# A change to a kernel

A Trainium2 kernel in raw Bass. Each change is traced through the code before it is run; then its result is given, and at the end why.

## The inputs

From the reference program:

~~~python
D_MODEL = 1024
BATCH = 1
SEQ = 512
DEPTH = 2
M_HEADS = 4
M_HEAD_DIM = 256
M_WIDTH = M_HEADS * M_HEAD_DIM
M_CHUNK = 128
CONV_WIDTH = 5
ATT_SLOTS = 8
ATT_HEAD_DIM = 64
ATT_PATTERNS = ((128, 1), (512, 4), (2048, 16))
N_PATTERNS = 3
ATT_HEADS = ATT_SLOTS * N_PATTERNS
ATT_WIDTH = ATT_HEADS * ATT_HEAD_DIM
ATT_OUT = ATT_SLOTS * ATT_HEAD_DIM
D_FF = -(-8 * D_MODEL // (3 * 256)) * 256
DN_ALPHA = (2 * DEPTH) ** 0.25
DN_BETA = (8 * DEPTH) ** -0.25
LN_EPS = 1e-5
NEG = -1e30
IN_SECTIONS = (2 * M_WIDTH, M_WIDTH, M_WIDTH, 4 * M_HEADS, 3 * ATT_WIDTH, 2 * D_MODEL)
N_IN = sum(IN_SECTIONS)
HEAD_DIM = 64
EPS = 1e-6
LRU_WIDTH = D_MODEL // 2
LRU_BLOCKS = 8
LRU_BLOCK = LRU_WIDTH // LRU_BLOCKS
LRU_CONV = 4
LRU_C = 8.0
SB_HEADS = 8
SB_WIDTH = SB_HEADS * HEAD_DIM
Q_BLOCK = 128
N_EVEN_SPLITS = 5
SWA_HEADS = D_MODEL // HEAD_DIM
SWA_KV_HEADS = 4
SWA_GROUP = SWA_HEADS // SWA_KV_HEADS
WINDOW = 128
D_FF_2 = 2816
FFN_CONV = 3
N_EVEN = (DEPTH + 1) // 2
def setup_inputs(seed=0):
    out = dict(first_inputs(seed))
    for name, value in second_inputs(seed + 1).items():
        if name != "x":
            out[name + "_2"] = value
    return out
def setup_inputs(seed=0):
    import zlib
    import numpy as np
    out = dict(_drawn_inputs(seed))
    spreads = {}
    factors = {'conv_w': 5.983,
     'conv_b': 64.0,
     'gn_w': 8.0,
     'b_ada': 5.513,
     'norm_mix_g_2': 8.0,
     'norm_ffn_g_2': 7.621,
     'ev_conv_b_2': 4.595,
     'ev_ba_2': 8.0,
     'ev_bx_2': 8.0,
     'ev_qn_g_2': 8.0,
     'ev_kn_g_2': 21.799,
     'od_qn_g_2': 24.319,
     'od_kn_g_2': 28.196,
     'od_sinks_2': 64.0,
     'ffn_conv_b_2': 8.0}
    for name, (base, spread) in spreads.items():
        noise = np.random.default_rng([zlib.crc32(name.encode()), seed]).standard_normal(out[name].shape)
        drawn = base * np.exp(spread * noise) if base else spread * noise
        out[name] = __import__('jax').numpy.asarray(drawn.astype(out[name].dtype))
    for name, factor in factors.items():
        out[name] = (out[name] * factor).astype(out[name].dtype)
    return out
~~~

## The kernel

This version passes the check below. Parts that the changes do not touch are left out, as marked.

~~~python
from contextlib import ExitStack
import numpy as np
import concourse.bass as bass
from concourse import mybir
from concourse.alu_op_type import AluOpType as ALU
F32 = mybir.dt.float32
F32R = mybir.dt.float32r
ACT = mybir.ActivationFunctionType
AX = mybir.AxisListType
S = 512
D = 1024
NT = D // 128
FF = 2816
FT = FF // 128
ALPHA = float(4 ** 0.25)
# ... lines 16 to 23 left out
BASE = 16512
ARENA = BASE + 112 * KB + 256
# ... lines 26 to 60 left out
    at, plan = 0, {}
# ... lines 62 to 74 left out
    def bitcast(self, _):
        return self
# ... lines 77 to 85 left out
class Lane:
    def __init__(self, e, name, sems, count, at):
        self.e, self.name, self.sems, self.count, self.at, self.past = e, name, sems, count, at, {}
    def done(self, *keys, sem=None, by=1):
# ... lines 90 to 94 left out
        return self.sems.get(name), by
    def wait_ge(self, sem, n):
        if n > self.past.get(sem, 0):
            self.past[sem] = n
            self.e.wait_ge(self.sems.get(sem), n)
    def prior(self):
        return self.name, self.count.get(self.name, 0)
    def af(self, o, i, f, *keys, **k):
        return self.e.activation(o, i, f, **k).then_inc(*self.done(*keys))
    def cp(self, o, i, *keys):
        if self.name == "act":
            return self.e.activation(o, i, ACT.Copy).then_inc(*self.done(*keys))
        return self.e.tensor_copy(o, i).then_inc(*self.done(*keys))
    def tt(self, o, a, b, op, *keys):
        return self.e.tensor_tensor(o, a, b, op).then_inc(*self.done(*keys))
    def ts(self, o, a, s1, s2, op0, op1, *keys):
        if s2 is None:
            return self.e.tensor_scalar(o, a, s1, None, op0).then_inc(*self.done(*keys))
        return self.e.tensor_scalar(o, a, s1, s2, op0, op1).then_inc(*self.done(*keys))
    def stt(self, o, a, s, b, op0, op1, *keys):
        return self.e.scalar_tensor_tensor(out=o, in0=a, scalar=s, in1=b, op0=op0, op1=op1).then_inc(*self.done(*keys))
    def recip(self, o, i, *keys):
        return self.e.reciprocal(o, i).then_inc(*self.done(*keys))
    def red(self, o, i, op, *keys, **k):
        return self.e.tensor_reduce(o, i, AX.X, op, **k).then_inc(*self.done(*keys))
    def scan(self, o, a, b, init, op0, op1, *keys):
        return self.e.tensor_tensor_scan(o, a, b, init, op0, op1).then_inc(*self.done(*keys))
    def memset(self, o, x, *keys):
        return self.e.memset(o, x).then_inc(*self.done(*keys))
    def asel(self, o, op, fill, step, *keys):
        return self.e.affine_select(out=o, in_=o, compare_op=op, fill=fill, base=0, pattern=[[step, 128]],
                                    channel_multiplier=-step).then_inc(*self.done(*keys))
    def dma(self, o, i, sem, *keys):
        return self.e.dma_start(o, i).then_inc(*self.done(*keys, sem=sem, by=16))
    def mm(self, o, l, r, start, stop, *keys):
        m = self.e.matmul(o, l, r, start=start, stop=stop)
        return m.then_inc(*self.done(*keys)) if keys else m
    def tr(self, o, i, idn, *keys):
        m = self.e.transpose(o, i, idn)
        return m.then_inc(*self.done(*keys)) if keys else m
def program(nc, A, out, order):
# ... lines 136 to 142 left out
    def on(name, *key):
        return name, 0 if dry else known[name, key[0] if len(key) == 1 else key]
    def at(name, kb, shape, dt=F32, base=ARENA):
        if dry:
            return Null()
        n = names[name] = names.get(name, 0) + 1
        return nc.alloc_sbuf_tensor_at(f"{name}_{n}", list(shape), dt, offset=base + int(kb * KB))
    def ring(name, kb, n, width, dt=F32, base=ARENA):
        step = width * 4 / KB
        return [at(f"{name}{i}", kb + i * step, [128, width], dt, base) for i in range(n)]
# ... lines 153 to 155 left out
    H = at("H", 52, [128, NT, S], F32, BASE)
    UH = at("UH", 68, [128, NT, S], F32R, BASE)
    UL = at("UL", 84, [128, NT, S], F32R, BASE)
    CO = at("CO", 100, [128, NCONST], F32, BASE)
# ... lines 160 to 166 left out
    SM = at("SM", cb, [128, 160], F32, BASE)
    cb += 0.625
    ST = at("ST", cb, [128, 3, 2, 4, 8], F32, BASE)
# ... lines 170 to 172 left out
    EM = at("EM", cb, [128, 2, 4, 4], F32, BASE)
    cb += 0.125
    ACC = at("ACC", cb, [128, 512], F32, BASE)
    assert cb + 2 <= 112.25, cb
    ident = CO[:, C_ID:C_ID + 128]
    ones = CO[:, C_ONE:C_ONE + 128]
    tri = CO[:, C_TRI:C_TRI + 128]
    onec = CO[:, C_ONE:C_ONE + 1]
    CS = SM[:, 0:16]
# ... lines 182 to 188 stand in the diff
        a = plan[(name, i)][0] + j
        return VT[:, a:a + n]
    def ad(blk, j, t=0, n=8):
        return AD[:, blk, 8 * j + t:8 * j + t + n]
    PS = [Null()] * 8 if dry else [nc.psum_tensor(f"ps{i}", [128, 512], F32).__enter__() for i in range(8)]
    bank_out, turn = {}, {}
    LIN, LIN4, AUX, ADA = (0, 1), (0, 1, 2, 3), (4, 5, 6), (7,)
    def bank(p, group, key, *emptied_by):
        b = group[turn.get(group, 0) % len(group)]
        turn[group] = turn.get(group, 0) + 1
        for name, k in bank_out.get(b, ()):
            p.wait_ge(*on(name, k))
        bank_out[b] = emptied_by
        bank_of[key] = b
        return PS[b]
    def ps(key):
        return PS[bank_of.get(key, 0)]
# ... lines 206 to 222 left out
        split, name, lay, k0, kn, c0, cw = chunks[i]
# ... lines 224 to 244 left out
    def pool_split(g, upto):
        while fed["pool"] < min(upto, len(chunks)):
            i = fed["pool"]
            fed["pool"] += 1
            if not chunks[i][0]:
                continue
            q, n = split_slot(i), chunks[i][4] * chunks[i][6]
            g.wait_ge(*on("act", "hi", i))
            g.tt(los[q][:, 0:n], raws[i % NRAW][:, 0:n], his[q][:, 0:n].bitcast(F32), ALU.subtract, ("lo", i))
    def soon(*key):
        return lin_end[key] + 1 + AHEAD
    def pe_lin(p, jobs, KT, XH, XL, xw=None, group=LIN):
        banks = [bank(p, group, key, ev) for key, _, _, _, ev in jobs]
        for k0 in range(0, KT, 8):
            kn = min(8, KT - k0)
            cs = [take((True, name, lay, k0, kn, c0, 128)) for _, name, lay, c0, _ in jobs]
            for kt in range(kn):
                k = k0 + kt
                for job, i, o in zip(jobs, cs, banks):
# ... lines 264 to 267 left out
                    if xw:
                        p.wait_ge(*xw(k)[0])
# ... lines 270 to 273 left out
                    if xw:
                        p.wait_ge(*xw(k)[1])
# ... lines 276 to 280 left out
    def pe_rows(p, key, name, lay, c0, blocks, group, emptied_by, XH, XL, xw, between=None):
        banks = [bank(p, group, key + (i,), emptied_by[i]) for i in range(len(blocks))]
        for k0 in range(0, NT, 2):
# ... lines 284 to 286 left out
            for kt in range(2):
                k = k0 + kt
                wh, wl = (x[q][:, kt * 512:(kt + 1) * 512] for x in (his, los))
                if xw:
                    p.wait_ge(*xw(k)[0])
# ... lines 292 to 306 left out
    def pe_fill(p):
# ... lines 308 to 311 left out
        blk, q = unit_of(u)
# ... lines 313 to 319 left out
    def dve_fill(v):
# ... lines 321 to 324 left out
        blk, q = unit_of(u)
# ... lines 326 to 347 left out
    def wait_ada(v, blk, *js):
        for j in js:
            v.wait_ge(*on("dve", "ad", 12 * blk + 2 * j + 1))
# ... lines 351 to 354 left out
    def vec_loads(s, some, sem):
        for name, nr, n in some:
            for i in range(n):
                a, _ = plan[(name, i)]
# ... lines 359 to 393 left out
        for _ in range(20):
            pe_fill(p)
        for kt in range(NT):
# ... lines 397 to 401 left out
    def dve_start(v):
# ... lines 403 to 406 left out
        for n in range(20):
            dve_fill(v)
            b, part = divmod(n - 7, 3)
# ... lines 410 to 422 left out
            else:
                v.wait_ge(*on("act", "xs", b))
# ... lines 425 to 428 left out
        v.ts(S1, ad(0, 1), 1.0, None, ALU.add, None)
        v.wait_ge(*v.prior())
        sq = norm_tiles("n0")[0]
        for kt in range(NT + 1):
            if kt < NT:
                if kt > 1:
                    v.wait_ge(*on("act", "uh", "n0", kt - 2))
                    v.wait_ge(*on("dve", "ul", "n0", kt - 2))
                v.wait_ge(*on("pe", "xt", kt))
# ... lines 438 to 444 stand in the diff
            a.af(CS[:, 8 * i:8 * i + 8], vec(cn, 0, 0, 8), ACT.Silu, ("cs", i))
        for b in range(4):
            r = ncol[:, 4 + b:5 + b]
            a.wait_ge(*on("dve", "xc", b))
            a.af(sqt[:, :], X0[:, b, :], ACT.Square, ("xv", b), accum_out=r)
            a.wait_ge(*on("dve", "xe", b))
            a.af(r, r, ACT.Sqrt, ("xs", b))
        act_split(a, 16 + AHEAD)
        sq = norm_tiles("n0")[0]
        for kt in range(NT):
            a.wait_ge(*on("dve", "s", "n0", kt))
# ... lines 456 to 470 left out
    def dve_vectors(v):
# ... lines 472 to 481 left out
        for i, (vn, sc) in enumerate((("ev_qn_g_2", 0.125), ("ev_kn_g_2", 1.0),
                                      ("od_qn_g_2", 0.125), ("od_kn_g_2", 1.0))):
            v.ts(QG[:, i:i + 1], vec(vn, 0, 0, 1), sc, None, ALU.mult, None, "qg")
    def act_vectors(a):
        a.wait_ge(*on("dve", "c8a"))
        a.af(C8, C8, ACT.Exp)
        a.wait_ge(*a.prior())
        a.af(C8, C8, ACT.Ln, "c8b", bias=1.0)
    def dve_decay(v):
        v.wait_ge(*on("act", "c8b"))
# ... lines 492 to 674 stand in the diff
        o = bank(p, AUX, ("ot", kt), ("act", ("ot", kt)))
        p.wait_ge(*on("dve", "H", rid, kt))
        for b in range(4):
            p.tr(o[:, b * 128:(b + 1) * 128], H[:, kt, b * 128:(b + 1) * 128], ident, *([("ot", kt)] if b == 3 else []))
    def act_turned(a, rid, kt):
# ... lines 680 to 683 left out
        for kt in stores:
# ... lines 685 to 689 left out
    for _ in range(2):
# ... lines 691 to 713 left out
    def pe_attention(p, lay, nid):
# ... lines 715 to 727 left out
        for n in range(26):
# ... lines 729 to 747 left out
            if 0 < n < 25:
# ... lines 749 to 753 left out
                for half in range(len(jobs) // 4):
                    o = bank(p, A_TR, ("tr", lay, m, half), (copy_lane(m, half), ("pt", lay, m, half)))
                    for i in range(4):
                        b, c0, w, _ = jobs[4 * half + i]
# ... lines 758 to 792 left out
        for i, (_, m) in enumerate(v_blocks(g)):
# ... lines 794 to 798 left out
    def act_attention(a, lay, scaled):
# ... lines 800 to 820 left out
        for n in range(26):
# ... lines 822 to 832 left out
            if n < 24:
                h, sc, W = n % 8, T["sx"][n % 3], 256 if g == 0 else 128
                a.wait_ge(*on("dve", "mx", lay, n))
                for b in range(4):
                    a.af(sc[:, b * W:(b + 1) * W], sc[:, b * W:(b + 1) * W], ACT.Exp,
                         *([("ex", lay, n)] if b == 3 else []),
                         bias=ST[:, g, 0, b, h:h + 1], accum_out=ST[:, g, 1, b, h:h + 1])
            if n > 1 and n % 2:
# ... lines 841 to 845 left out
                    a.cp(d, o[:, :], ("NUM", lay, P))
                else:
                    a.cp(d.rearrange("p (m r) -> p r m", r=4), o[:, :].rearrange("p (r m) -> p r m", r=4),
# ... lines 849 to 856 stand in the diff
        for n in range(26):
            g, h = divmod(n, 8)
            if n % 8 == 5 and g < 2:
# ... lines 860 to 913 left out
            o = ps(("tt", lay, g, kd))
# ... lines 915 to 974 left out
    for _ in range(2):
# ... lines 976 to 1001 left out
    def pe_item(p, lay, x):
# ... lines 1003 to 1005 left out
        if x[0] == "mq":
            _, h, i = x
# ... lines 1008 to 1319 left out
    def pool_mlstm(g, lay):
# ... lines 1321 to 1327 left out
        for it in range(4):
            for sub in range(4):
                if m_items(it, sub):
                    pool_split(g, lin_end[m_item_key(lay, m_items(it, sub))] + AHEAD)
                if sub < 2:
                    for t in range(4 * sub, 4 * sub + 4):
                        sb, d = divmod(t, 2)
                        c0, c1, _ = span(d, sb)
# ... lines 1336 to 1350 left out
    gt = []
    for _ in range(2):
        gt.append(dict(YAH=at("YAH", 32, [128, NT, S], F32R), YAL=at("YAL", 48, [128, NT, S], F32R),
                       SH=at("SH", 16, [128, NT, S], F32R), SL=at("SL", 64, [128, NT, S], F32R), sg=ring("sg", 82, 6, 512)))
# ... lines 1355 to 1359 left out
        T, A = gt[lay], att[lay]
        def lin(key, name, c0, ev, KT, XH, XL, xw=None):
# ... lines 1362 to 1377 left out
    def xs(lay):
        return lambda k: (on("act", "sh", lay, k), on(even_lane(k), "sl", lay, k))
# ... lines 1380 to 1417 left out
    def dve_gating(v, lay):
        T = gt[lay]
        def times(key, gate, t):
            v.wait_ge(*on("act", *gate))
# ... lines 1422 to 1458 left out
    ff = []
    for f in range(4):
        ff.append(dict(GH=at("GH", 0, [128, FT, S], F32R), GL=at("GL", 44, [128, FT, S], F32R), sg=ring("fg", 88, 3, 512),
                       conv=f > 1, lay=f % 2, names=(("w1", "w3", "w2") if f < 2 else
                                                    ("ffn_w_gate_2", "ffn_w_up_2", "ffn_w_down_2"))))
    def xg(f):
        return lambda k: (on("act", "gh", f, k), on(even_lane(k), "gl", f, k))
    def pe_ffn(p, f, nid):
        T = ff[f]
        n1, n2, _ = T["names"]
# ... lines 1469 to 1479 left out
    def act_ffn(a, f, scaled):
        T = ff[f]
        for m in range(FT):
            s = T["sg"][m % 3][:, :]
            act_split(a, soon("f1", f, m))
            if T["conv"]:
                a.wait_ge(*on("dve", "ft", f, m))
                a.af(s, s, ACT.Silu, ("fs", f, m))
            else:
                if m > 2:
                    a.wait_ge(*on(even_lane(m - 3), "gl", f, m - 3))
                a.wait_ge(*on("pe", "f1", f, m))
                a.af(s, ps(("f1", f, m))[:, :], ACT.Silu, ("fs", f, m))
# ... lines 1493 to 1509 stand in the diff
                v.wait_ge(*on("pe", "f1", f, m))
                taps(v, s, ("f1", f, m), 3, 2, lambda k: vec("ffn_conv_w_2", T["lay"], 22 * k + m, 1),
                     vec("ffn_conv_b_2", T["lay"], m, 1), ("ft", f, m))
            if m and even_lane(m - 1) == "dve":
                lo_ffn(v, f, m - 1)
            dve_fill(v)
            v.wait_ge(*on("act", "fs", f, m))
            v.wait_ge(*on("pe", "f2", f, m))
            v.tt(s[:, :], s[:, :], ps(("f2", f, m))[:, :], ALU.mult, ("fm", f, m))
# ... lines 1519 to 1546 left out
    EV = dict(YH=at("YH", 0, [128, NT, S], F32R), YL=at("YL", 16, [128, NT, S], F32R), XR=at("XR", 32, [128, 4, S]),
              GR=at("GR", 40, [128, 4, S]), QK=at("QK", 48, [128, 8, S]), V=at("V", 64, [128, 4, 512]),
              BD=at("BD", 72, [128, 2, 4, 128]), RG=[at(f"RG{i}", 76 + 2 * i, [8, S]) for i in range(2)],
              tmp=ring("etmp", 82.125, 6, 512), sq=ring("esq", 24, 4, 512),
              zs=[at(f"zs{i}", (32, 37, 42, 72)[i], [128, 1280]) for i in range(4)],
              sp=[at(f"sp{i}", 77 + 5 * i, [128, 1280]) for i in range(3)])
# ... lines 1553 to 1558 left out
        def lin(key, c0, ev, xw=None):
# ... lines 1560 to 1624 left out
    def xy(k):
        return on("act", "eyh", k), on("dve", "eyl", k)
    def act_even(a):
# ... lines 1628 to 1658 left out
        def squares(w):
# ... lines 1660 to 1709 left out
                a.cp(EV["YH"][:, 4 + i, :], ps(("epv", i))[:, :], ("eyh", 4 + i))
# ... lines 1711 to 1745 left out
            v.tt(EV["YL"][:, i, :], lru_tiles(i)[2][:, :], EV["YH"][:, i, :].bitcast(F32), ALU.subtract, ("eyl", i))
# ... lines 1747 to 1793 left out
                v.tt(EV["YL"][:, 4 + i, :], ps(("epv", i))[:, :], EV["YH"][:, 4 + i, :].bitcast(F32), ALU.subtract,
                     ("eyl", 4 + i))
# ... lines 1796 to 1810 left out
    OD = dict(YH=at("OYH", 0, [128, NT, S], F32R), YL=at("OYL", 16, [128, NT, S], F32R), QT=at("QT", 32, [128, NT, S]),
              KT=at("KT", 48, [128, 2, 640]), V=at("OV", 53, [128, 4, 256]), MK=at("MK", 57, [128, 1024]),
              KD=at("KD", 61, [128, 4, 640]), sx=ring("ox", 71, 3, 1024), pt=ring("op", 83, 2, 1024), RG=at("ORG", 91, [8, S]),
              tmp=ring("otmp", 16, 4, 512))
# ... lines 1815 to 1817 left out
        def q(i, xw=None):
            pe_lin(p, [(("oq", i), "od_w_in_2", 0, 128 * i, ("act", ("oq", i)))], NT, UH, UL, None, LIN4)
        pe_lin(p, [(("ok", i), "od_w_in_2", 0, 1024 + 128 * i, ("act", ("ok", i))) for i in range(2)], NT, UH, UL, xu(nid), LIN4)
        cs = [take((True, "od_w_in_2", 0, 4 * i, 4, 1280, 256)) for i in range(2)]
# ... lines 1822 to 1886 left out
    def xo(k):
        return on("act", "oyh", k), on("dve", "oyl", k)
    def act_odd(a, after):
# ... lines 1890 to 1896 left out
            a.cp(T["KT"][:, i, 128:640], ps(("ok", i))[:, :], ("ok", i))
# ... lines 1898 to 1917 left out
        def squares(w):
# ... lines 1919 to 1948 left out
                a.cp(T["YH"][:, i, :], ps(("opv", i))[:, :], ("oyh", i))
# ... lines 1950 to 2003 left out
                v.tt(T["YL"][:, i, :], ps(("opv", i))[:, :], T["YH"][:, i, :].bitcast(F32), ALU.subtract, ("oyl", i))
# ... lines 2005 to 2013 left out
    def last(rid):
        return on("pe", (rid, NT - 1))
    def mod_of(nid):
        return {"n1": (0, 4, 3), "n2": (1, 1, 0), "n3": (1, 4, 3), "n5": (2, 1, 0), "n6": (2, 4, 3), "n7": (3, 1, 0),
                "n8": (3, 4, 3)}[nid]
    def tensor(e):
        p = Lane(e, "pe", sems, count, at_)
        pe_start(p)
        for lay in range(2):
            n = 2 * lay
# ... lines 2024 to 2044 stand in the diff
        for lay in range(2):
            n = 2 * lay
# ... lines 2047 to 2104 stand in the diff
        for lay in range(2):
            n = 2 * lay
# ... lines 2107 to 2136 stand in the diff
        for engine in (tensor, scalar, vector, gpsimd, sync):
            engine(Null())
        return {"at": at_, "chunks": chunks, "lin": lin_end, "bank": bank_of, "ada": ada_chunk, "names": list(count)}
    with ExitStack() as ctx:
# ... lines 2141 to 2159 left out
    arrays, A = {}, {}
# ... lines 2161 to 2164 left out
        A[name] = nc.dram_tensor(f"in_{name}", a.shape, _mybir.dt.from_np(a.dtype), kind="ExternalInput").ap()
# ... lines 2166 to 2170 left out
~~~

## The check

Each version is built for the chip and then run in the instruction-level simulator with its race detector on. The run must end, and the outputs must be finite and agree with the reference within bounds. A version can fail by a data race, a semaphore race, a deadlock, NaN or inf, wrong values, a read of memory that it has not written, or a refusal by the build. The simulator fills memory that was never written with NaN and refuses most reads of bytes that still belong to an earlier tile.

## Change 1, to the kernel above

~~~diff
--- before.py
+++ after.py
@@ -182,7 +182,7 @@
     BG = SM[0:16, 16:18]
     SK = SM[0:1, 20:36]
     SKB, C8, LM, QG = SM[:, 36:52], SM[:, 52:56], SM[:, 56:60], SM[:, 60:64]
-    S1, B1, GB = (SM[:, 64 + 8 * i:72 + 8 * i] for i in range(3))
+    S1, B1, GB, SG, KG = (SM[:, 64 + 8 * i:72 + 8 * i] for i in range(5))
     EPS_LN, EPS_RMS, WARM = SM[:, 104:105], SM[:, 105:106], SM[:, 106:107]
     DN = SM[:, 120:128]
     def vec(name, i, j, n=1):
@@ -438,7 +438,9 @@
                 v.ts(sq[kt % 2][:, :], ps(("xt", kt))[:, :], S1[:, kt:kt + 1], ad(0, 0, kt, 1), ALU.mult, ALU.add,
                      ("s", "n0", kt))
             if kt:
-                dve_lo(v, "n0", kt - 1, sq)
+                v.wait_ge(*on("act", "uh", "n0", kt - 1))
+                v.tt(UL[:, kt - 1, :], sq[(kt - 1) % 2][:, :], UH[:, kt - 1, :].bitcast(F32), ALU.subtract,
+                     ("ul", "n0", kt - 1))
     def act_start(a):
         a.wait_ge(*on("dve", "vt", 0))
         for i, cn in enumerate(("c", "c_2")):
@@ -492,183 +494,251 @@
         v.tt(C8, C8, LM, ALU.add)
         v.wait_ge(*v.prior())
         v.ts(C8, C8, 8.0, None, ALU.mult, None, "c8")
+    tiles = {}
     def norm_tiles(nid):
-        if ("nrm", nid) not in tiles:
-            tiles["nrm", nid] = ring("nrm", 88, 2, 512), at("nrd", 92, [128, S])
-        return tiles["nrm", nid]
-    tiles = {}
+        if nid not in tiles:
+            tiles[nid] = (ring("nrm", 88, 2, 512), at("nsq", 94, [128, S], F32, BASE), at("nsum", 96, [128, S], F32, BASE),
+                          at("nrd", 92, [128, S]), at("nmu", 98, [128, S], F32, BASE))
+        return tiles[nid]
     def lo_lane(nid, kt):
-        return "pool" if nid != "n0" and kt in (1, 3, 5) else "dve"
+        return "pool" if nid != "n0" and kt in (3, 5, 7) else "dve"
     def xu(nid):
         return lambda k: (on("act", "uh", nid, k), on(lo_lane(nid, k), "ul", nid, k))
-    def dve_lo(v, nid, kt, sq):
-        if lo_lane(nid, kt) == "dve":
-            v.wait_ge(*on("act", "uh", nid, kt))
-            v.tt(UL[:, kt, :], sq[kt % 2][:, :], UH[:, kt, :].bitcast(F32), ALU.subtract, ("ul", nid, kt))
     def pool_lo(g, nid):
         sq = norm_tiles(nid)[0]
-        for kt in (1, 3, 5):
-            g.wait_ge(*on("act", "uh", nid, kt))
-            g.tt(UL[:, kt, :], sq[kt % 2][:, :], UH[:, kt, :].bitcast(F32), ALU.subtract, ("ul", nid, kt))
-    def pe_norm_ln(p, nid, mod):
-        sq = norm_tiles(nid)[0]
-        o = bank(p, AUX, ("var", nid), ("act", ("sd", nid)))
         for kt in range(NT):
-            p.wait_ge(*on("act", "sqr", nid, kt))
-            p.mm(o[:, :], ones, sq[kt % 2][:, :], kt == 0, kt == NT - 1, ("tot", nid, kt))
-        if not mod:
-            o = bank(p, AUX, ("sums", nid), ("act", ("sd", "n5")))
-            for kt in range(NT):
-                p.wait_ge(*on("act", "sqn", nid, kt))
-                p.mm(o[:, :], ones, sq[kt % 2][:, :], kt == 0, kt == NT - 1, ("ton", nid, kt))
-    def dve_norm_ln(v, nid, rid, g, b, keep, mod, scaled_before):
-        sq, R = norm_tiles(nid)
-        if scaled_before:
-            v.wait_ge(*on("act", "Hs", scaled_before, NT - 1))
-        if mod:
-            blk, jsc, jsh = mod
-            wait_ada(v, blk, jsc, jsh)
-            v.ts(S1, ad(blk, jsc), 1.0, None, ALU.add, None)
-            v.wait_ge(*v.prior())
-            v.tt(B1, S1, b, ALU.mult)
-            v.wait_ge(*v.prior())
-            v.tt(B1, B1, ad(blk, jsh), ALU.add)
-        v.ts(GB, b, keep, None, ALU.mult, None, ("gb", nid))
-        v.wait_ge(*on("pe", "sum", rid))
-        for kt in range(NT):
-            v.wait_ge(*on("dve", "H", rid, kt))
-            v.stt(H[:, kt, :], ps(("sum", rid))[:, :], -1.0 / D, H[:, kt, :], ALU.mult, ALU.add, ("Hc", nid, kt))
-        v.wait_ge(*on("act", "sd", nid))
-        v.recip(R[:, :], R[:, :])
-        v.wait_ge(*v.prior())
-        if not mod:
-            for kt in range(NT):
-                v.stt(H[:, kt, :], H[:, kt, :], g[:, kt:kt + 1], R[:, :], ALU.mult, ALU.mult)
-                v.wait_ge(*v.prior())
-                v.ts(H[:, kt, :], H[:, kt, :], keep, GB[:, kt:kt + 1], ALU.mult, ALU.add, ("Hn", kt))
-            return
-        for kt in range(NT + 1):
-            if kt < NT:
-                v.stt(H[:, kt, :], H[:, kt, :], g[:, kt:kt + 1], R[:, :], ALU.mult, ALU.mult)
-                v.wait_ge(*v.prior())
-                if kt > 1:
-                    v.wait_ge(*on("act", "uh", nid, kt - 2))
-                    v.wait_ge(*on(lo_lane(nid, kt - 2), "ul", nid, kt - 2))
-                v.ts(sq[kt % 2][:, :], H[:, kt, :], S1[:, kt:kt + 1], B1[:, kt:kt + 1], ALU.mult, ALU.add, ("s", nid, kt))
-            if kt:
-                dve_lo(v, nid, kt - 1, sq)
-    def act_norm_ln(a, nid, mod):
-        sq, R = norm_tiles(nid)
-        for kt in range(NT):
-            a.wait_ge(*on("dve", "Hc", nid, kt))
-            if kt > 1:
-                a.wait_ge(*on("pe", "tot", nid, kt - 2))
-            a.af(sq[kt % 2][:, :], H[:, kt, :], ACT.Square, ("sqr", nid, kt))
-        a.wait_ge(*on("pe", "tot", nid, NT - 1))
-        a.wait_ge(*on("dve", "eps"))
-        a.af(R[:, :], ps(("var", nid))[:, :], ACT.Sqrt, ("sd", nid), scale=1.0 / D, bias=EPS_LN)
-        if not mod:
-            act_warm(a)
-            for kt in range(NT):
-                a.wait_ge(*on("dve", "Hn", kt))
-                if kt > 1:
-                    a.wait_ge(*on("pe", "ton", nid, kt - 2))
-                a.af(sq[kt % 2][:, :], H[:, kt, :], ACT.Square, ("sqn", nid, kt))
-            return
-        for kt in range(NT):
-            a.wait_ge(*on("dve", "s", nid, kt))
-            a.cp(UH[:, kt, :], sq[kt % 2][:, :], ("uh", nid, kt))
-    def act_scaled(a, nid, kt, keep):
-        a.wait_ge(*on("dve", "gb", nid))
-        a.wait_ge(*on("dve", "s", nid, kt))
-        a.af(H[:, kt, :], H[:, kt, :], ACT.Identity, ("Hs", nid, kt), scale=keep, bias=GB[:, kt:kt + 1])
-    def act_warm(a):
-        a.wait_ge(*on("dve", "eps"))
-        a.wait_ge(*a.prior())
-        a.af(WARM, EPS_LN, ACT.Sqrt)
-    def dve_norm_rms(v, nid, g, mod):
-        sq, R = norm_tiles(nid)
-        blk, jsc, jsh = mod
-        wait_ada(v, blk, jsc, jsh)
-        v.ts(S1, ad(blk, jsc), 1.0, None, ALU.add, None)
-        v.wait_ge(*v.prior())
-        v.tt(S1, S1, g, ALU.mult)
-        v.wait_ge(*on("act", "sd", nid))
-        v.recip(R[:, :], R[:, :])
-        v.wait_ge(*v.prior())
+            if lo_lane(nid, kt) == "pool":
+                g.wait_ge(*on("act", "uh", nid, kt))
+                g.tt(UL[:, kt, :], sq[kt % 2][:, :], UH[:, kt, :].bitcast(F32), ALU.subtract, ("ul", nid, kt))
+    def dve_u(v, nid, shift, centred):
+        sq, _, _, R, _ = norm_tiles(nid)
         for kt in range(NT + 1):
             if kt < NT:
                 s = sq[kt % 2][:, :]
                 if kt > 1:
                     v.wait_ge(*on("act", "uh", nid, kt - 2))
                     v.wait_ge(*on(lo_lane(nid, kt - 2), "ul", nid, kt - 2))
-                v.tt(s, H[:, kt, :], R[:, :], ALU.mult)
+                if centred:
+                    v.wait_ge(*centred(kt))
+                pool = lo_lane(nid, kt) == "pool"
+                v.stt(s, H[:, kt, :], SG[:, kt:kt + 1], R[:, :], ALU.mult, ALU.mult, None if pool else ("s", nid, kt))
+                if pool:
+                    v.wait_ge(*v.prior())
+                    v.ts(s, s, shift[:, kt:kt + 1], None, ALU.add, None, ("s", nid, kt))
+            if kt and lo_lane(nid, kt - 1) == "dve":
+                v.wait_ge(*on("act", "uh", nid, kt - 1))
+                v.stt(UL[:, kt - 1, :], sq[(kt - 1) % 2][:, :], shift[:, kt - 1:kt], UH[:, kt - 1, :].bitcast(F32),
+                      ALU.add, ALU.subtract, ("ul", nid, kt - 1))
+    def act_u(a, nid, shift):
+        sq = norm_tiles(nid)[0]
+        for kt in range(NT):
+            a.wait_ge(*on("dve", "s", nid, kt))
+            if lo_lane(nid, kt) == "pool":
+                a.cp(UH[:, kt, :], sq[kt % 2][:, :], ("uh", nid, kt))
+            else:
+                a.af(UH[:, kt, :], sq[kt % 2][:, :], ACT.Identity, ("uh", nid, kt), bias=shift[:, kt:kt + 1])
+    SQ_ORDER = (0, 1, 5, 2, 3, 6, 4, 7)
+    SQ_AT = {5: (0, 1, 2), 6: (3, 4, 5), 7: (6, 7)}
+    def less_mean(nid, rid, kt):
+        return on("dve", "Hp", nid, kt) if kt < 5 else on("dve", "H", rid, kt)
+    def sq_tile(nid, j):
+        sq, P2, _, _, _ = norm_tiles(nid)
+        return sq[(j - 1) % 2] if j else P2
+    def pe_norm_ln(p, nid, rid, mod):
+        sq, P2, CSUM, _, _ = norm_tiles(nid)
+        od = bank(p, AUX, ("dsum", nid), ("act", ("dc", nid)))
+        ov = bank(p, AUX, ("var", nid), ("dve", ("var", nid)))
+        p.wait_ge(*on("dve", "cs", nid))
+        p.mm(od[:, :], ones, CSUM[:, :], True, False)
+        p.wait_ge(*on("pool", "p2", nid, 6))
+        p.mm(ov[:, :], ones, P2[:, :], True, False)
+        p.wait_ge(*on("dve", "H", rid, 7))
+        p.mm(od[:, :], ones, H[:, 7, :], False, True, ("dsum", nid))
+        p.wait_ge(*on("act", "sq", nid, 7))
+        p.mm(ov[:, :], ones, sq_tile(nid, 7)[:, :], False, True, ("var", nid))
+        if not mod:
+            o = bank(p, AUX, ("sums", nid), ("act", ("sd", "n5")))
+            for kt in range(NT):
+                p.wait_ge(*on("act", "sqn", nid, kt))
+                p.mm(o[:, :], ones, sq[kt % 2][:, :], kt == 0, kt == NT - 1, ("ton", nid, kt))
+    def dve_columns(v, nid, g, b, keep, mod):
+        v.wait_ge(*v.prior())
+        if mod:
+            blk, jsc, jsh = mod
+            wait_ada(v, blk, jsc, jsh)
+            v.ts(S1, ad(blk, jsc), 1.0, None, ALU.add, None)
+            v.wait_ge(*v.prior())
+            v.tt(SG, S1, g, ALU.mult)
+            if b is not None:
+                v.tt(B1, S1, b, ALU.mult)
                 v.wait_ge(*v.prior())
-                v.ts(s, s, S1[:, kt:kt + 1], ad(blk, jsh, kt, 1), ALU.mult, ALU.add, ("s", nid, kt))
-            if kt:
-                dve_lo(v, nid, kt - 1, sq)
-    def act_norm_rms(a, nid, squares):
-        sq, R = norm_tiles(nid)
+                v.tt(B1, B1, ad(blk, jsh), ALU.add)
+        if b is not None:
+            v.ts(KG, g, keep, None, ALU.mult, None)
+            v.ts(GB, b, keep, None, ALU.mult, None, ("gb", nid))
+    def dve_norm_ln(v, nid, rid, g, b, mod):
+        sq, P2, CSUM, R, MU = norm_tiles(nid)
+        def centre(kt):
+            v.wait_ge(*on("act", "sq", nid, SQ_ORDER.index(kt)))
+            v.tt(H[:, kt, :], H[:, kt, :], MU[:, :], ALU.subtract, ("Hd", nid, kt))
+        v.wait_ge(*on("act", "dc", nid))
+        centre(0)
+        centre(1)
+        v.wait_ge(*on("act", "dq", nid))
+        v.wait_ge(*on("pe", "var", nid))
+        v.stt(R[:, :], ps(("var", nid))[:, :], 1.0 / D, P2[:, :], ALU.mult, ALU.subtract, ("var", nid))
+        centre(2)
+        centre(3)
+        v.wait_ge(*on("act", "sd", nid))
+        v.recip(R[:, :], R[:, :])
+        v.wait_ge(*v.prior())
+        if not mod:
+            for kt in range(NT):
+                if kt > 3:
+                    v.wait_ge(*on("pool", "Hd", nid, kt))
+                v.stt(H[:, kt, :], H[:, kt, :], g[:, kt:kt + 1], R[:, :], ALU.mult, ALU.mult, ("Hg", kt))
+            for kt in range(NT):
+                v.wait_ge(*on("act", "sqn", nid, kt))
+                v.ts(H[:, kt, :], H[:, kt, :], b[:, kt:kt + 1], None, ALU.add, None, ("Hn", kt))
+            return
+        dve_u(v, nid, B1, lambda kt: on("dve" if kt < 4 else "pool", "Hd", nid, kt))
+    def pool_norm_ln(g, nid):
+        MU = norm_tiles(nid)[4]
+        g.wait_ge(*on("act", "dc", nid))
+        for kt in range(4, NT):
+            g.wait_ge(*on("act", "sq", nid, SQ_ORDER.index(kt)))
+            g.tt(H[:, kt, :], H[:, kt, :], MU[:, :], ALU.subtract, ("Hd", nid, kt))
+    def act_norm_ln(a, nid, b, mod):
+        sq, P2, _, R, MU = norm_tiles(nid)
+        a.wait_ge(*on("pe", "dsum", nid))
+        a.af(MU[:, :], ps(("dsum", nid))[:, :], ACT.Copy, ("dc", nid), scale=1.0 / D)
+        a.wait_ge(*a.prior())
+        a.af(P2[:, :], MU[:, :], ACT.Square, ("dq", nid))
+        a.wait_ge(*on("dve", "eps"))
+        a.wait_ge(*on("dve", "var", nid))
+        a.af(R[:, :], R[:, :], ACT.Sqrt, ("sd", nid), scale=1.0, bias=EPS_LN)
+        if not mod:
+            for kt in range(NT):
+                a.wait_ge(*on("dve", "Hg", kt))
+                if kt > 1:
+                    a.wait_ge(*on("pe", "ton", nid, kt - 2))
+                a.af(sq[kt % 2][:, :], H[:, kt, :], ACT.Square, ("sqn", nid, kt), bias=b[:, kt:kt + 1])
+            return
+        act_u(a, nid, B1)
+    def dve_scaled(v, nid, kt):
+        R = norm_tiles(nid)[3]
+        if kt > 3:
+            v.wait_ge(*on("pool", "Hd", nid, kt))
+        v.stt(H[:, kt, :], H[:, kt, :], KG[:, kt:kt + 1], R[:, :], ALU.mult, ALU.mult, ("Hk", nid, kt))
+    def act_scaled(a, nid, kt):
+        a.wait_ge(*on("dve", "Hk", nid, kt))
+        a.af(H[:, kt, :], H[:, kt, :], ACT.Identity, ("Hs", nid, kt), bias=GB[:, kt:kt + 1])
+    def act_warm(a):
+        a.wait_ge(*on("dve", "eps"))
+        a.wait_ge(*a.prior())
+        a.af(WARM, EPS_LN, ACT.Sqrt)
+    def dve_norm_rms(v, nid, mod):
+        R = norm_tiles(nid)[3]
+        v.wait_ge(*on("act", "sd", nid))
+        v.recip(R[:, :], R[:, :])
+        v.wait_ge(*v.prior())
+        dve_u(v, nid, ad(mod[0], mod[2]), None)
+    def act_norm_rms(a, nid, squares, mod):
+        R = norm_tiles(nid)[3]
         a.wait_ge(*on("pe", *squares))
         a.wait_ge(*on("dve", "eps"))
         b = ("sums", "n4") if squares[0] == "ton" else squares
         a.af(R[:, :], ps(b)[:, :], ACT.Sqrt, ("sd", nid), scale=1.0 / D, bias=EPS_RMS)
-        for kt in range(NT):
-            a.wait_ge(*on("dve", "s", nid, kt))
-            a.cp(UH[:, kt, :], sq[kt % 2][:, :], ("uh", nid, kt))
-    def sum_tiles(rid):
-        if ("rsq", rid) not in tiles:
-            tiles["rsq", rid] = ring("rsq", 88, 2, 512), at("rsum", 92, [128, S])
-        return tiles["rsq", rid]
-    def pe_residual(p, rid, name, lay, KT, XH, XL, xw, sums, emptied_by=None, fill=False):
-        sq, part = sum_tiles(rid)
+        act_u(a, nid, ad(mod[0], mod[2]))
+    def pe_residual(p, rid, nid, name, lay, KT, XH, XL, xw, sums, fill=False):
         for m in range(NT):
             if fill:
                 pe_fill(p)
             pe_lin(p, [((rid, m), name, lay, m * 128, ("dve", ("H", rid, m)))], KT, XH, XL, xw if m == 0 else None, LIN4)
             if sums == "turned" and m:
                 pe_turned(p, rid, m - 1)
+            if sums == "means" and m == 4:
+                o = bank(p, AUX, ("prov", nid), ("dve", ("Hp", nid, 4)))
+                p.wait_ge(*on("dve", "part", nid, 3))
+                p.mm(o[:, :], ones, norm_tiles(nid)[2][:, :], True, True, ("prov", nid))
         if sums == "turned":
             return pe_turned(p, rid, NT - 1)
-        o = bank(p, AUX, ("sum", rid), emptied_by)
-        p.wait_ge(*on("dve", "part", rid, NT - 2))
-        p.mm(o[:, :], ones, part[:, :], True, False)
-        if sums == "means":
-            p.wait_ge(*on("dve", "H", rid, NT - 1))
-            p.mm(o[:, :], ones, H[:, NT - 1, :], False, True, ("sum", rid))
-        else:
-            p.wait_ge(*on("act", "sq", rid, NT - 1))
-            p.mm(o[:, :], ones, sq[(NT - 2) % 2][:, :], False, True, ("sum", rid))
-    def dve_residual(v, rid, gate, sums, kept, fill=False):
-        sq, part = sum_tiles(rid)
+        if sums == "squares":
+            o = bank(p, AUX, ("sum", rid), ("act", ("sd", nid)))
+            p.wait_ge(*on("dve", "p2", nid, NT - 2))
+            p.mm(o[:, :], ones, norm_tiles(nid)[1][:, :], True, False)
+            p.wait_ge(*on("act", "sq", nid, NT - 1))
+            p.mm(o[:, :], ones, sq_tile(nid, NT - 1)[:, :], False, True, ("sum", rid))
+    def dve_residual(v, rid, nid, gate, sums, kept, columns=None, fill=False):
+        if nid:
+            _, P2, CSUM, _, _ = norm_tiles(nid)
+        def less(m, *keys):
+            v.stt(H[:, m, :], ps(("prov", nid))[:, :], -1.0 / 512, H[:, m, :], ALU.mult, ALU.add, *keys)
         for m in range(NT):
             if fill:
                 dve_fill(v)
-            v.wait_ge(*kept(m))
+            if m == NT - 1 and columns:
+                dve_columns(v, nid, *columns)
+            if sums == "means" and m > 4:
+                v.wait_ge(*on("dve", "pre", nid, m))
+            else:
+                v.wait_ge(*kept(m))
             v.wait_ge(*on("pe", (rid, m)))
             v.stt(H[:, m, :], ps((rid, m))[:, :], gate[:, m:m + 1], H[:, m, :], ALU.mult, ALU.add, ("H", rid, m))
-            if sums == "means" and 0 < m < NT - 1:
-                v.wait_ge(*v.prior())
-                v.tt(part[:, :], H[:, 0, :] if m == 1 else part[:, :], H[:, m, :], ALU.add, ("part", rid, m))
+            if sums == "means":
+                if 0 < m < 4:
+                    v.wait_ge(*v.prior())
+                    v.tt(CSUM[:, :], H[:, 0, :] if m == 1 else CSUM[:, :], H[:, m, :], ALU.add, ("part", nid, m))
+                elif m == 4:
+                    v.wait_ge(*on("pe", "prov", nid))
+                    for x in (5, 6, 7):
+                        v.wait_ge(*kept(x))
+                        less(x, ("pre", nid, x))
+                    v.wait_ge(*on("dve", "H", rid, 1))
+                    less(0, ("Hp", nid, 0))
+                    less(1, ("Hp", nid, 1))
+                elif m == 5:
+                    v.wait_ge(*on("dve", "H", rid, 4))
+                    less(2, ("Hp", nid, 2))
+                    less(3, ("Hp", nid, 3))
+                elif m == 6:
+                    v.wait_ge(*v.prior())
+                    v.tt(CSUM[:, :], H[:, 5, :], H[:, 6, :], ALU.add)
+                    less(4, ("Hp", nid, 4))
+                    v.wait_ge(*v.prior())
+                    v.tt(CSUM[:, :], CSUM[:, :], H[:, 4, :], ALU.add, ("cs", nid))
             elif sums == "squares" and 0 < m < NT - 1:
                 v.wait_ge(*v.prior())
-                v.wait_ge(*on("act", "sq", rid, m))
-                v.tt(part[:, :], part[:, :], sq[(m - 1) % 2][:, :], ALU.add, ("part", rid, m))
-    def act_residual(a, rid, sums, chunks_to):
+                v.wait_ge(*on("act", "sq", nid, m))
+                v.tt(P2[:, :], P2[:, :], sq_tile(nid, m)[:, :], ALU.add, ("p2", nid, m))
+    def act_residual(a, rid, nid, sums, chunks_to):
         if sums != "turned":
             act_warm(a)
-        sq, part = sum_tiles(rid)
         for m in range(NT):
             act_split(a, chunks_to(m))
             if sums == "squares":
                 if m > 2:
-                    a.wait_ge(*on("dve", "part", rid, m - 2))
+                    a.wait_ge(*on("dve", "p2", nid, m - 2))
                 a.wait_ge(*on("dve", "H", rid, m))
-                a.af(part[:, :] if m == 0 else sq[(m - 1) % 2][:, :], H[:, m, :], ACT.Square, ("sq", rid, m))
+                a.af(sq_tile(nid, m)[:, :], H[:, m, :], ACT.Square, ("sq", nid, m))
+            elif sums == "means":
+                for j in SQ_AT.get(m, ()):
+                    a.wait_ge(*less_mean(nid, rid, SQ_ORDER[j]))
+                    if j > 2:
+                        a.wait_ge(*on("pool", "p2", nid, j - 2))
+                    a.af(sq_tile(nid, j)[:, :], H[:, SQ_ORDER[j], :], ACT.Square, ("sq", nid, j))
             elif sums == "turned" and m:
                 act_turned(a, rid, m - 1)
         if sums == "turned":
             act_turned(a, rid, NT - 1)
+    def pool_residual(g, rid, nid, sums):
+        for m in range(NT):
+            pool_split(g, soon(rid, m))
+            for j in SQ_AT.get(m, ()) if sums == "means" else ():
+                if 0 < j < 7:
+                    g.wait_ge(*on("act", "sq", nid, j))
+                    g.wait_ge(*g.prior())
+                    g.tt(norm_tiles(nid)[1][:, :], norm_tiles(nid)[1][:, :], sq_tile(nid, j)[:, :], ALU.add, ("p2", nid, j))
     OT = at("OT", 68, [128, 4, D], F32, BASE)
     stores = {3: (0, 4), 5: (4, 6), 6: (6, 7), 7: (7, 8)}
     def pe_turned(p, rid, kt):
@@ -849,8 +919,11 @@
                          ("NUM", lay, P))
             if scaled and 2 <= n < 2 + NT:
                 scaled(n - 2)
-    def dve_attention(v, lay):
+    def dve_attention(v, lay, scaled):
         T = att[lay]
+        if scaled:
+            for kt in range(NT):
+                scaled(kt)
         copy_v(v, lay, 0)
         if lay == 0:
             dve_vectors(v)
@@ -1493,17 +1566,20 @@
             act_split(a, soon("f2", f, m))
             a.wait_ge(*on("dve", "fm", f, m))
             a.cp(T["GH"][:, m, :], s, ("gh", f, m))
-            if scaled and m < NT:
-                scaled(m)
+            if scaled and 0 < m <= NT:
+                scaled(m - 1)
     def lo_ffn(e, f, m):
         T = ff[f]
         e.wait_ge(*on("act", "gh", f, m))
         e.tt(T["GL"][:, m, :], T["sg"][m % 3][:, :], T["GH"][:, m, :].bitcast(F32), ALU.subtract, ("gl", f, m))
-    def dve_ffn(v, f):
+    def dve_ffn(v, f, nid=None):
         T = ff[f]
         for m in range(FT):
             s = T["sg"][m % 3]
             dve_fill(v)
+            if nid and m < 2:
+                for kt in range(4 * m, 4 * m + 4):
+                    dve_scaled(v, nid, kt)
             if T["conv"]:
                 if m > 2:
                     v.wait_ge(*on(even_lane(m - 3), "gl", f, m - 3))
@@ -2024,21 +2100,19 @@
             pe_attention(p, lay, f"n{n}")
             pe_mlstm(p, lay)
             pe_gating(p, lay)
-            pe_residual(p, f"r{n}", "w_out", lay, NT, gt[lay]["SH"], gt[lay]["SL"], xs(lay), "means",
-                        ("dve", ("Hc", f"n{n + 1}", NT - 1)), True)
-            pe_norm_ln(p, f"n{n + 1}", True)
+            pe_residual(p, f"r{n}", f"n{n + 1}", "w_out", lay, NT, gt[lay]["SH"], gt[lay]["SL"], xs(lay), "means", True)
+            pe_norm_ln(p, f"n{n + 1}", f"r{n}", True)
             pe_ffn(p, lay, f"n{n + 1}")
-            pe_residual(p, f"r{n + 1}", "w2", lay, FT, ff[lay]["GH"], ff[lay]["GL"], xg(lay), "means",
-                        ("dve", ("Hc", f"n{n + 2}", NT - 1)), True)
-            pe_norm_ln(p, f"n{n + 2}", lay == 0)
+            pe_residual(p, f"r{n + 1}", f"n{n + 2}", "w2", lay, FT, ff[lay]["GH"], ff[lay]["GL"], xg(lay), "means", True)
+            pe_norm_ln(p, f"n{n + 2}", f"r{n + 1}", lay == 0)
         pe_even(p, "n5")
-        pe_residual(p, "r4", "ev_w_out_2", 0, NT, EV["YH"], EV["YL"], xy, "squares", ("act", ("sd", "n6")))
+        pe_residual(p, "r4", "n6", "ev_w_out_2", 0, NT, EV["YH"], EV["YL"], xy, "squares")
         pe_ffn(p, 2, "n6")
-        pe_residual(p, "r5", "ffn_w_down_2", 0, FT, ff[2]["GH"], ff[2]["GL"], xg(2), "squares", ("act", ("sd", "n7")), True)
+        pe_residual(p, "r5", "n7", "ffn_w_down_2", 0, FT, ff[2]["GH"], ff[2]["GL"], xg(2), "squares", True)
         pe_odd(p, "n7")
-        pe_residual(p, "r6", "od_w_out_2", 0, NT, OD["YH"], OD["YL"], xo, "squares", ("act", ("sd", "n8")))
+        pe_residual(p, "r6", "n8", "od_w_out_2", 0, NT, OD["YH"], OD["YL"], xo, "squares")
         pe_ffn(p, 3, "n8")
-        pe_residual(p, "r7", "ffn_w_down_2", 1, FT, ff[3]["GH"], ff[3]["GL"], xg(3), "turned", None, True)
+        pe_residual(p, "r7", None, "ffn_w_down_2", 1, FT, ff[3]["GH"], ff[3]["GL"], xg(3), "turned", True)
     def scalar(e):
         a = Lane(e, "act", sems, count, at_)
         act_start(a)
@@ -2047,58 +2121,63 @@
             for kt in range(NT):
                 a.wait_ge(*on("act", "uh", f"n{n}", kt))
                 a.wait_ge(*on(lo_lane(f"n{n}", kt), "ul", f"n{n}", kt))
+                if lay:
+                    a.wait_ge(*on("dve", "Hk", "n2", kt))
             a.dma(att[lay]["ND0"][:, :], A["nd0"], "nd0", ("lay", lay))
-            act_attention(a, lay, (lambda kt: act_scaled(a, "n2", kt, ALPHA)) if lay else None)
+            act_attention(a, lay, (lambda kt: act_scaled(a, "n2", kt)) if lay else None)
             act_mlstm(a, lay)
             act_gating(a, lay)
-            act_residual(a, f"r{n}", "means", lambda m: soon(f"r{n}", m))
-            act_norm_ln(a, f"n{n + 1}", True)
-            act_ffn(a, lay, lambda kt: act_scaled(a, f"n{n + 1}", kt, ALPHA))
-            act_residual(a, f"r{n + 1}", "means", lambda m: soon(f"r{n + 1}", m))
-            act_norm_ln(a, f"n{n + 2}", lay == 0)
-        act_norm_rms(a, "n5", ("ton", "n4", NT - 1))
+            act_residual(a, f"r{n}", f"n{n + 1}", "means", lambda m: soon(f"r{n}", m))
+            act_norm_ln(a, f"n{n + 1}", None, True)
+            act_ffn(a, lay, lambda kt: act_scaled(a, f"n{n + 1}", kt))
+            act_residual(a, f"r{n + 1}", f"n{n + 2}", "means", lambda m: soon(f"r{n + 1}", m))
+            act_norm_ln(a, f"n{n + 2}", vec("ln2_b", lay, 0, 8), lay == 0)
+        act_norm_rms(a, "n5", ("ton", "n4", NT - 1), mod_of("n5"))
         act_even(a)
-        act_residual(a, "r4", "squares", lambda m: soon("r4", m))
-        act_norm_rms(a, "n6", ("sum", "r4"))
+        act_residual(a, "r4", "n6", "squares", lambda m: soon("r4", m))
+        act_norm_rms(a, "n6", ("sum", "r4"), mod_of("n6"))
         act_ffn(a, 2, None)
-        act_residual(a, "r5", "squares", lambda m: soon("r5", m))
-        act_norm_rms(a, "n7", ("sum", "r5"))
+        act_residual(a, "r5", "n7", "squares", lambda m: soon("r5", m))
+        act_norm_rms(a, "n7", ("sum", "r5"), mod_of("n7"))
         act_odd(a, [on(lo_lane("n7", kt), "ul", "n7", kt) for kt in range(NT)])
-        act_residual(a, "r6", "squares", lambda m: soon("r6", m))
-        act_norm_rms(a, "n8", ("sum", "r6"))
+        act_residual(a, "r6", "n8", "squares", lambda m: soon("r6", m))
+        act_norm_rms(a, "n8", ("sum", "r6"), mod_of("n8"))
         act_ffn(a, 3, None)
-        act_residual(a, "r7", "turned", lambda m: soon("r7", m))
+        act_residual(a, "r7", None, "turned", lambda m: soon("r7", m))
     def vector(e):
         v = Lane(e, "dve", sems, count, at_)
         dve_start(v)
         for lay in range(2):
             n = 2 * lay
-            dve_attention(v, lay)
+            dve_attention(v, lay, (lambda kt: dve_scaled(v, "n2", kt)) if lay else None)
             dve_mlstm(v, lay)
             dve_gating(v, lay)
             if even_lane(NT - 1) == "dve":
                 lo_mix(v, lay, NT - 1)
-            h = f"n{n}"
-            dve_residual(v, f"r{n}", ad(lay, 2), "means", lambda m: on("act", "Hs", h, m), True)
-            dve_norm_ln(v, f"n{n + 1}", f"r{n}", vec("ln1_g", lay, 0, 8), vec("ln1_b", lay, 0, 8), ALPHA,
-                        mod_of(f"n{n + 1}"), "n2" if lay else None)
-            dve_ffn(v, lay)
-            h1 = f"n{n + 1}"
-            dve_residual(v, f"r{n + 1}", ad(lay, 5), "means", lambda m: on("act", "Hs", h1, m), True)
-            dve_norm_ln(v, f"n{n + 2}", f"r{n + 1}", vec("ln2_g", lay, 0, 8), vec("ln2_b", lay, 0, 8),
-                        1.0 if lay else ALPHA, None if lay else mod_of("n2"), f"n{n + 1}")
-        dve_norm_rms(v, "n5", vec("norm_mix_g_2", 0, 0, 8), mod_of("n5"))
+            h, h1, h2 = (f"n{n + i}" for i in range(3))
+            dve_residual(v, f"r{n}", h1, ad(lay, 2), "means", lambda m: on("act", "Hs", h, m),
+                         (vec("ln1_g", lay, 0, 8), vec("ln1_b", lay, 0, 8), ALPHA, mod_of(h1)), True)
+            dve_norm_ln(v, h1, f"r{n}", vec("ln1_g", lay, 0, 8), vec("ln1_b", lay, 0, 8), True)
+            dve_ffn(v, lay, h1)
+            dve_residual(v, f"r{n + 1}", h2, ad(lay, 5), "means", lambda m: on("act", "Hs", h1, m),
+                         (vec("ln2_g", lay, 0, 8), vec("ln2_b", lay, 0, 8), ALPHA, None if lay else mod_of(h2)), True)
+            dve_norm_ln(v, h2, f"r{n + 1}", vec("ln2_g", lay, 0, 8), vec("ln2_b", lay, 0, 8), lay == 0)
+        dve_columns(v, "n5", vec("norm_mix_g_2", 0, 0, 8), None, 1.0, mod_of("n5"))
+        dve_norm_rms(v, "n5", mod_of("n5"))
         dve_even(v)
-        dve_residual(v, "r4", ad(2, 2), "squares", lambda m: on("dve", "Hn", m))
-        dve_norm_rms(v, "n6", vec("norm_ffn_g_2", 0, 0, 8), mod_of("n6"))
+        dve_residual(v, "r4", "n6", ad(2, 2), "squares", lambda m: on("dve", "Hn", m),
+                     (vec("norm_ffn_g_2", 0, 0, 8), None, 1.0, mod_of("n6")))
+        dve_norm_rms(v, "n6", mod_of("n6"))
         dve_ffn(v, 2)
-        dve_residual(v, "r5", ad(2, 5), "squares", lambda m: on("dve", "H", "r4", m), True)
-        dve_norm_rms(v, "n7", vec("norm_mix_g_2", 1, 0, 8), mod_of("n7"))
+        dve_residual(v, "r5", "n7", ad(2, 5), "squares", lambda m: on("dve", "H", "r4", m),
+                     (vec("norm_mix_g_2", 1, 0, 8), None, 1.0, mod_of("n7")), True)
+        dve_norm_rms(v, "n7", mod_of("n7"))
         dve_odd(v)
-        dve_residual(v, "r6", ad(3, 2), "squares", lambda m: on("dve", "H", "r5", m))
-        dve_norm_rms(v, "n8", vec("norm_ffn_g_2", 1, 0, 8), mod_of("n8"))
+        dve_residual(v, "r6", "n8", ad(3, 2), "squares", lambda m: on("dve", "H", "r5", m),
+                     (vec("norm_ffn_g_2", 1, 0, 8), None, 1.0, mod_of("n8")))
+        dve_norm_rms(v, "n8", mod_of("n8"))
         dve_ffn(v, 3)
-        dve_residual(v, "r7", ad(3, 5), "turned", lambda m: on("dve", "H", "r6", m), True)
+        dve_residual(v, "r7", None, ad(3, 5), "turned", lambda m: on("dve", "H", "r6", m), None, True)
     def gpsimd(e):
         g = Lane(e, "pool", sems, count, at_)
         pool_start(g)
@@ -2107,30 +2186,26 @@
             pool_attention(g, lay, f"n{n}", last("r1") if lay else on("pe", "xt", NT - 1))
             pool_mlstm(g, lay)
             pool_gating(g, lay)
-            for m in range(NT):
-                pool_split(g, soon(f"r{n}", m))
+            pool_residual(g, f"r{n}", f"n{n + 1}", "means")
+            pool_norm_ln(g, f"n{n + 1}")
             pool_lo(g, f"n{n + 1}")
             pool_ffn(g, lay)
-            for m in range(NT):
-                pool_split(g, soon(f"r{n + 1}", m))
+            pool_residual(g, f"r{n + 1}", f"n{n + 2}", "means")
+            pool_norm_ln(g, f"n{n + 2}")
             if lay == 0:
                 pool_lo(g, "n2")
         pool_lo(g, "n5")
         pool_even(g, last("r3"))
-        for m in range(NT):
-            pool_split(g, soon("r4", m))
+        pool_residual(g, "r4", "n6", "squares")
         pool_lo(g, "n6")
         pool_ffn(g, 2)
-        for m in range(NT):
-            pool_split(g, soon("r5", m))
+        pool_residual(g, "r5", "n7", "squares")
         pool_lo(g, "n7")
         pool_odd(g, last("r5"))
-        for m in range(NT):
-            pool_split(g, soon("r6", m))
+        pool_residual(g, "r6", "n8", "squares")
         pool_lo(g, "n8")
         pool_ffn(g, 3)
-        for m in range(NT):
-            pool_split(g, soon("r7", m))
+        pool_residual(g, "r7", None, "turned")
     def sync(e):
         sp_program(Lane(e, "sp", sems, count, at_))
     if dry:
~~~

### Trace

1. Hunks in order.
 - SM views: `S1, B1, GB` gain `SG` (SM 88:96) and `KG` (96:104).
 - `dve_start`: the "n0" lo subtraction is inlined.
 - Norm and residual section: P2, CSUM and MU at BASE+94, 96 and 98 KB; Pool takes lo tiles 3, 5, 7; LayerNorm gets a provisional mean, early squares and a mean correction. PSUM keys "prov", "dsum" and "var" use AUX banks 4, 5, 6.
 - Attention: DVE performs the first half of the `n2` scaling.
 - FFN: DVE scales at m = 0, 1; ACT finishes with `scaled(m - 1)`.
 - Engine programs: new arguments, `Hk` waits, `pool_residual`, `pool_norm_ln`.

2. Column space. KG ends at 64+40 = 104 and EPS_LN is SM[:,104:105], so the printed views are disjoint. `ncol` is defined in lines left out. Its printed uses are in start code, before SG is first written at r0.

3. Inlined n0. `lo_lane` gives "dve" for n0, so the subtraction and the key ("ul","n0",kt) match what `xu` waits for. Closed.

4. Scratch addresses. UL covers BASE 84..100 KB at 2 KB per kt, so P2 is UL[5], CSUM is UL[6] and MU is UL[7]. Could a live UL be overwritten?
 - CSUM is first written after `on("pe", (rid, 1))`. P2 is first written after Hp 0 or H 0. The residual follows all UL products on PE, and the Trainium skill's TensorE page says matmuls complete in program order.
 - UL[5] is next written by Pool after uh 5. This follows s 5, sd, and the DVE read of P2. UL[6] follows dsum. UL[7] follows s 7, which waits for Pool Hd 7; DVE's own four MU reads came earlier. Closed.

5. Provisional mean by hand.
 - DVE m=1: CSUM = H0+H1. m=2 adds H2, m=3 adds H3 (part 3). PE issues prov after lin 4, needing only part 3.
 - DVE m=4 writes H4 and waits for prov. It subtracts prov/512 from the kept 5, 6, 7 (after `kept(x)`), then from 0 and 1.
 - m=5 waits for pre 5, adds its product, then treats 2 and 3. m=6 waits for pre 6, sets CSUM = H5+H6, treats 4, waits, and adds H4 (cs). m=7 waits for pre 7.
 - The sum over 0..3 is now zero over 512 features, so CSUM plus H7 is the full sum. This is right up to rounding.
 - The prov bank's last reader is Hp 4, which is its `emptied_by`.

6. Squares. ACT m=5 does j=0,1,2 (tiles 0,1,5); m=6 does j=3,4,5 (2,3,6); m=7 does j=6,7 (4,7).
 - j=0 goes to P2, j=1 to sq[0], j=2 to sq[1]. j=3 reuses sq[0] after p2 1, and j=7 reuses sq[0] after p2 5.
 - Pool adds j=1..6, each after `g.prior()` and sq j. PE adds P2 after p2 6, and tile 7 after sq 7. All eight squares are counted once.

7. Is there a cycle of waits? Pool at m=5 waits for sq 2, which needs H5. H5 needs lin 5, whose chunks ACT and Pool split before reaching their squares, since both call split with `soon(rid, 5)` first. ACT j=3 waits for p2 1, which Pool made at m=5. ACT j=6 waits for Hp 4 from DVE m=6. PE prov needs DVE m=3, already past. No cycle appears in the printed lines.

8. `wait_ada` in `dve_columns` waits on DVE itself. At m=7 it stands after the last `dve_fill`, so the number of fills before it equals the old one. The r4, r6 and n5 places also have the old fill count. Closed.

9. Variance. ACT writes MU after dsum, then P2 = MU² after its own prior. Does it overwrite P2 under PE's read? The order on PE is CSUM, P2, then H7 with the dsum increment; completion in program order puts the P2 read before dsum. DVE forms var/D − P2 with one PSUM and one SBUF input after dq and pe var, which is legal. The od and ov groups are consecutive AUX banks, so their start flags do not meet.

10. Centring. DVE takes 0..3, Pool 4..7. Each waits for the square of its tile, and both wait for dc, which follows the PE read of H7. `dve_u` waits for the proper lane through `centred`. Pool has only SBUF operands.

11. `dve_u`, kt=0: stt writes sq[0], ACT adds the shift into UH, and at kt=1 DVE computes (sq[0]+shift)−UH with slice 0:1. kt=3 is a Pool tile: DVE waits, adds the shift in place, ACT copies and Pool subtracts. kt=5 waits for uh 3 and Pool ul 3. kt=8 handles only tile 7, which is Pool's. The stt for a Pool tile passes `None` as a key to `done`, whose body is left out; no reader asks for that key.

12. R's extended life. R is ARENA+92, and FFN sg[2] is 88+4 = 92: the same bytes. DVE reads R at m=0 and m=1 in `dve_scaled`. ACT first writes sg[2] at m=2 with no gl wait. Does the read come first? ACT at m=1 waited for fm 1, a DVE count after all eight Hk increments, before its GH copy. Ordered. sg[0] and sg[1] are written after pe f1, whose `xu` waits cover every lo tile.
 For n2, `dve_attention` scales before its own work, and ACT waits for all Hk before ND0. Pool's attention body and the tile offsets are left out, so a Pool write at 92 cannot be examined.

13. Columns reuse. GB and KG are rewritten at m=7; all Hs were awaited through `kept(7)` at m=4. Before that, ACT's B1 reads ended with the uh increments DVE waited for. SG is visible to DVE through the prior after recip. ACT sees GB through Hk.

14. Unmodulated n4. DVE forms Hg, ACT squares Hg+b, and DVE adds b only after sqn. The n5 Sqrt overwrites R after ton 7, hence after every Hg. Keep 1.0 is preserved, since KG is unused there. PE's "sums" takes the prov bank, released by Hp 4. Closed.

15. RMS path. P2 replaces the old part tile; sq[(m−1)%2] reuse waits for p2 m−2. PE waits for p2 6 and sq 7. The shift is AD block jsh, and S1·g is now SG, the same formula.

16. Weighing: no fault is found in printed lines. The riskiest access is ACT's write to sg[2] over R, closed by `a.wait_ge(*on("dve", "fm", f, m))` at m=1. Remaining doubt lies in Pool's unseen attention writes while n2's R stays live. The forecast is a pass.

Verdict before the run: it passes the check (chance of passing: 78 in 100).

### Result

The version passed the check. It also gave the right result on a Trainium2 chip.

## Why change 1 passed

A near version was refused by the build:

~~~text
ValueError: I-25280: Engine Pool is invalid for TensorScalarPtr instruction. Must be DVE. A scalar_tensor_tensor runs only on the Vector engine (DVE), and the compiler refuses the program. Use nc.vector.scalar_tensor_tensor
  line 2183, in gpsimd: pool_lo(g, f"n{n + 1}", B1)
  line 515, in pool_lo: lo_u(g, nid, kt, shift)
  line 509, in lo_u: e.stt(UL[:, kt, :], norm_tiles(nid)[0][kt % 2][:, :], shift[:, kt:kt + 1], UH[:, kt, :].bitcast(F32),
  line 115, in stt: return self.e.scalar_tensor_tensor(out=o, in0=a, scalar=s, in1=b, op0=op0, op1=op1).then_inc(*self.done(*keys))
~~~

From that version to this one (the hunks that bear on the fault; 3 others are left out):

~~~diff
--- before.py
+++ after.py
@@ -505,17 +505,15 @@
     def xu(nid):
         return lambda k: (on("act", "uh", nid, k), on(lo_lane(nid, k), "ul", nid, k))
-    def lo_u(e, nid, kt, shift):
-        e.wait_ge(*on("act", "uh", nid, kt))
-        e.stt(UL[:, kt, :], norm_tiles(nid)[0][kt % 2][:, :], shift[:, kt:kt + 1], UH[:, kt, :].bitcast(F32),
-              ALU.add, ALU.subtract, ("ul", nid, kt))
-    def pool_lo(g, nid, shift):
+    def pool_lo(g, nid):
+        sq = norm_tiles(nid)[0]
         for kt in range(NT):
             if lo_lane(nid, kt) == "pool":
-                g.wait_ge(*on("dve", "s", nid, kt))
-                lo_u(g, nid, kt, shift)
+                g.wait_ge(*on("act", "uh", nid, kt))
+                g.tt(UL[:, kt, :], sq[kt % 2][:, :], UH[:, kt, :].bitcast(F32), ALU.subtract, ("ul", nid, kt))
     def dve_u(v, nid, shift, centred):
         sq, _, _, R, _ = norm_tiles(nid)
         for kt in range(NT + 1):
             if kt < NT:
+                s = sq[kt % 2][:, :]
                 if kt > 1:
                     v.wait_ge(*on("act", "uh", nid, kt - 2))
@@ -523,12 +521,21 @@
                 if centred:
                     v.wait_ge(*centred(kt))
-                v.stt(sq[kt % 2][:, :], H[:, kt, :], SG[:, kt:kt + 1], R[:, :], ALU.mult, ALU.mult, ("s", nid, kt))
+                pool = lo_lane(nid, kt) == "pool"
+                v.stt(s, H[:, kt, :], SG[:, kt:kt + 1], R[:, :], ALU.mult, ALU.mult, None if pool else ("s", nid, kt))
+                if pool:
+                    v.wait_ge(*v.prior())
+                    v.ts(s, s, shift[:, kt:kt + 1], None, ALU.add, None, ("s", nid, kt))
             if kt and lo_lane(nid, kt - 1) == "dve":
-                lo_u(v, nid, kt - 1, shift)
+                v.wait_ge(*on("act", "uh", nid, kt - 1))
+                v.stt(UL[:, kt - 1, :], sq[(kt - 1) % 2][:, :], shift[:, kt - 1:kt], UH[:, kt - 1, :].bitcast(F32),
+                      ALU.add, ALU.subtract, ("ul", nid, kt - 1))
     def act_u(a, nid, shift):
         sq = norm_tiles(nid)[0]
         for kt in range(NT):
             a.wait_ge(*on("dve", "s", nid, kt))
-            a.af(UH[:, kt, :], sq[kt % 2][:, :], ACT.Identity, ("uh", nid, kt), bias=shift[:, kt:kt + 1])
+            if lo_lane(nid, kt) == "pool":
+                a.cp(UH[:, kt, :], sq[kt % 2][:, :], ("uh", nid, kt))
+            else:
+                a.af(UH[:, kt, :], sq[kt % 2][:, :], ACT.Identity, ("uh", nid, kt), bias=shift[:, kt:kt + 1])
     SQ_ORDER = (0, 1, 5, 2, 3, 6, 4, 7)
     SQ_AT = {5: (0, 1, 2), 6: (3, 4, 5), 7: (6, 7)}
@@ -2181,20 +2189,20 @@
             pool_residual(g, f"r{n}", f"n{n + 1}", "means")
             pool_norm_ln(g, f"n{n + 1}")
-            pool_lo(g, f"n{n + 1}", B1)
+            pool_lo(g, f"n{n + 1}")
             pool_ffn(g, lay)
             pool_residual(g, f"r{n + 1}", f"n{n + 2}", "means")
             pool_norm_ln(g, f"n{n + 2}")
             if lay == 0:
-                pool_lo(g, "n2", B1)
-        pool_lo(g, "n5", ad(2, 0))
+                pool_lo(g, "n2")
+        pool_lo(g, "n5")
         pool_even(g, last("r3"))
         pool_residual(g, "r4", "n6", "squares")
-        pool_lo(g, "n6", ad(2, 3))
+        pool_lo(g, "n6")
         pool_ffn(g, 2)
         pool_residual(g, "r5", "n7", "squares")
-        pool_lo(g, "n7", ad(3, 0))
+        pool_lo(g, "n7")
         pool_odd(g, last("r5"))
         pool_residual(g, "r6", "n8", "squares")
-        pool_lo(g, "n8", ad(3, 3))
+        pool_lo(g, "n8")
         pool_ffn(g, 3)
         pool_residual(g, "r7", None, "turned")
~~~

The easiest place to break was the low half of the split tiles given to Pool. The shift must be in the tile before UH is subtracted. On DVE tiles one `v.stt` adds `shift[:, kt - 1:kt]` and subtracts UH. The near version issued that same form on Pool through `lo_u(g, nid, kt, shift)`. The build refused it: "Engine Pool is invalid for TensorScalarPtr instruction. Must be DVE."

This version keeps Pool tiles 3, 5 and 7 legal in three matching parts. DVE waits on its own stt and runs `v.ts(s, s, shift[:, kt:kt + 1], None, ALU.add, None, ("s", nid, kt))`. ACT then uses `a.cp` with no bias, so the shift is not added twice. Pool runs a plain `g.tt(..., ALU.subtract, ("ul", nid, kt))` after `on("act", "uh", nid, kt)`. The `s` key is attached only to the `ts`, so ACT cannot copy an unshifted tile.

The deciding rule comes from the message. The Trainium skill's GPSIMD page describes a Pool `TENSOR_TENSOR`. Three other hunks between the two versions are left out here, and whether they were needed is not shown: the refusal stopped the build at the stt.

The trace in hindsight. Step 11 decided the case: it followed tile 3 through the shift, copy and subtraction. It and step 10 did not ask whether Pool may run the opcode; step 10 checked only operand memory, so the near version's fault was not named. Step 11 left the body of `done` open for a `None` key, step 2 the definition of `ncol`, and step 12 Pool's attention body and offsets while R stays live. The pass shows that none of these broke the simulated run, and the chip gave the right result.

To carry over. When elementwise work is shared with Pool, check the instruction form as well as the operands: a `scalar_tensor_tensor` runs only on DVE. If a shift moves to another engine to avoid it, check that each tile receives it exactly once before the copy.
